# A change to a kernel

A Trainium2 kernel in Tile for eight cores. Each change is traced through the code before it is run; then its result is given, and at the end why.

## The inputs

From the reference program:

~~~python
D_MODEL = 1024
BATCH = 1
SEQ = 4096
DEPTH = 1
N_META = 16
GRID_W = 64
HEAD_DIM = 64
N_Q_HEADS = 8
N_KV_HEADS = 2
GQA_GROUP = N_Q_HEADS // N_KV_HEADS
ATTN_WIDTH = N_Q_HEADS * HEAD_DIM
KV_WIDTH = N_KV_HEADS * HEAD_DIM
FOURIER_GROUPS = 8
FOURIER_GROUP_DIM = 64
FOURIER_WIDTH = FOURIER_GROUPS * FOURIER_GROUP_DIM
MIX_WIDTH = FOURIER_WIDTH + ATTN_WIDTH
IN_WIDTH = 2 * FOURIER_WIDTH + ATTN_WIDTH + 2 * KV_WIDTH + ATTN_WIDTH
SPLIT_POINTS = (FOURIER_WIDTH, 2 * FOURIER_WIDTH, 2 * FOURIER_WIDTH + ATTN_WIDTH,
                2 * FOURIER_WIDTH + ATTN_WIDTH + KV_WIDTH,
                2 * FOURIER_WIDTH + ATTN_WIDTH + 2 * KV_WIDTH)
Q_BLOCK = 128
ROPE_THETA = 10000.0
AXIS_ROT_DIM = HEAD_DIM // 2
AXIS_N_FREQ = AXIS_ROT_DIM // 2
EPS = 1e-6
kernel_name = "hymba_fnet_axial_gqa_encoder"
_drawn_inputs = setup_float32
def setup_float32(seed: int = 0) -> dict:
    key = jax.random.key(0)
    ks = jax.random.split(key, 10)
    f32 = jnp.float32
    x = jax.random.normal(ks[0], (BATCH, SEQ, D_MODEL), f32)
    meta_tokens = jax.random.normal(ks[1], (N_META, D_MODEL), f32)
    norm_g = 1.0 + 0.05 * jax.random.normal(ks[2], (DEPTH, D_MODEL), f32)
    w_in = jax.random.normal(ks[3], (DEPTH, D_MODEL, IN_WIDTH), f32) * D_MODEL ** -0.5
    w_fmix = jax.random.normal(ks[4], (DEPTH, FOURIER_GROUPS, FOURIER_GROUP_DIM, FOURIER_GROUP_DIM), f32) * FOURIER_GROUP_DIM ** -0.5
    b_fmix = 0.02 * jax.random.normal(ks[5], (DEPTH, FOURIER_GROUPS, FOURIER_GROUP_DIM), f32)
    q_norm_g = 1.0 + 0.05 * jax.random.normal(ks[6], (DEPTH, HEAD_DIM), f32)
    k_norm_g = 1.0 + 0.05 * jax.random.normal(ks[7], (DEPTH, HEAD_DIM), f32)
    w_out = jax.random.normal(ks[8], (DEPTH, MIX_WIDTH, D_MODEL), f32) * MIX_WIDTH ** -0.5
    final_g = 1.0 + 0.05 * jax.random.normal(ks[9], (D_MODEL,), f32)
    return {"x": x, "meta_tokens": meta_tokens, "norm_g": norm_g, "w_in": w_in,
            "w_fmix": w_fmix, "b_fmix": b_fmix, "q_norm_g": q_norm_g, "k_norm_g": k_norm_g,
            "w_out": w_out, "final_g": final_g}
def setup_float32(seed=0):
    import zlib
    import numpy as np
    out = dict(_drawn_inputs(seed))
    spreads = {}
    factors = {'meta_tokens': 3.13, 'norm_g': 2.687, 'b_fmix': 6.819, 'q_norm_g': 8.0, 'k_norm_g': 8.0}
    for name, (base, spread) in spreads.items():
        noise = np.random.default_rng([zlib.crc32(name.encode()), seed]).standard_normal(out[name].shape)
        drawn = base * np.exp(spread * noise) if base else spread * noise
        out[name] = __import__('jax').numpy.asarray(drawn.astype(out[name].dtype))
    for name, factor in factors.items():
        out[name] = (out[name] * factor).astype(out[name].dtype)
    return out
def setup_inputs():
    return {k: jnp.asarray(v).astype(jnp.bfloat16) for k, v in setup_float32(0).items()}
~~~

## The kernel

This version passes the check below.

~~~python
import contextlib
import numpy as np
import concourse.bass as bass
import concourse.tile as tile
from concourse import mybir
F32 = mybir.dt.float32
F16 = mybir.dt.float16
BF16 = mybir.dt.bfloat16
AF = mybir.ActivationFunctionType
ALU = mybir.AluOpType
AX = mybir.AxisListType
P = 128
NC = 8
L = 4112
META = 16
TOK = 4096
D = 1024
MY = TOK // NC
EPS = 1e-6
CORES = [list(range(NC))]
PADF = 16
KW = 272
SHIFT = 73.0
L_LO = 7e-33
L_HI = 1e38
A_HI = 6e4
def input_shard_spec():
    return {}
def _dft_tables():
    n = np.concatenate([META + np.arange(2048), np.arange(META)])
    k = 1 + 256 * np.arange(NC)[:, None] + np.arange(KW)[None, :]
    k = k.reshape(-1)
    ph = (n[:, None].astype(np.int64) * k[None, :]) % L
    th = 2.0 * np.pi * ph / L
    wc = np.ones(len(n))
    wc[n == 2056] = 0.5
    wc[n > 2056] = 0.0
    ws = np.ones(len(n))
    ws[n > 2056] = 0.0
    c = np.zeros((17 * P, NC * KW), np.float16)
    s = np.zeros((17 * P, NC * KW), np.float16)
    c[: len(n)] = (np.cos(th) * wc[:, None]).astype(np.float16)
    s[: len(n)] = (np.sin(th) * ws[:, None]).astype(np.float16)
    t = np.stack([c, s], 0).reshape(2, 17, P, NC, KW)
    return np.ascontiguousarray(t.transpose(3, 2, 1, 0, 4))
def _channel_tables():
    c = np.arange(64)
    C = np.cos(2 * np.pi * np.outer(c, np.arange(33)) / 64) / 32.0
    S = np.sin(2 * np.pi * np.outer(c, np.arange(1, 32)) / 64) / 32.0
    cs = np.zeros((P, 128))
    for g in range(2):
        cs[64 * g:64 * g + 64, 33 * g:33 * g + 33] = C
        cs[64 * g:64 * g + 64, 66 + 31 * g:66 + 31 * g + 31] = S
    rt = np.zeros((P, 128))
    sc = 32.0 / np.sqrt(L * 64.0)
    for g in range(2):
        b = 64 * g
        rt[b + 0, 33 * g] = sc
        rt[b + 32, 33 * g + 32] = sc
        for m in range(1, 32):
            rt[b + m, 33 * g + m] = sc
            rt[b + 64 - m, 33 * g + m] = sc
            rt[b + m, 66 + 31 * g + m - 1] = -sc
            rt[b + 64 - m, 66 + 31 * g + m - 1] = sc
    flip = rt.copy()
    flip[:, 66:] *= -1
    return cs.astype(np.float16), np.concatenate([rt, flip], 1).astype(np.float32)
def _rope_tables():
    r = np.arange(NC)[:, None]
    i = np.arange(256)[None, :]
    j = np.concatenate([3840 - 256 * r + i, 256 * r + i], 1).reshape(-1)
    row = (j // 64 - 32).astype(np.float32)
    col = (j % 64 - 32).astype(np.float32)
    fr = (1.0 / (10000.0 ** (np.arange(16, dtype=np.float32) * 2.0 / 32))).astype(np.float32)
    ang = np.concatenate([row[:, None] * fr, col[:, None] * fr], -1)
    t = np.concatenate([np.cos(ang), np.sin(ang)], -1).astype(np.float32)
    return np.ascontiguousarray(t.reshape(NC, 4, P, 64).transpose(0, 2, 1, 3))
def _perm_tables():
    I = np.eye(P)
    m = np.zeros((P, 64))
    for n in range(16):
        m[n, n] = 1
        m[n, 16 + n] = 1 if n else 0
        m[n, 32 + n] = 1
        if n:
            m[16 + 16 - n, n] = 1
            m[16 + 16 - n, 16 + n] = -1
    for h in range(15):
        m[32 + h, 49 + h] = 1
    return np.concatenate([I, m], 1).astype(np.float16)
def kernel(tc, ins, outs):
    nc = tc.nc
    out = outs[0]
    x = ins["x"]
    w_in = ins["w_in"]
    tabs_d = nc.inline_tensor(_dft_tables(), name="dft_tab")
    cs_np, rt_np = _channel_tables()
    cs_d = nc.inline_tensor(cs_np, name="chan_tab")
    rt_d = nc.inline_tensor(rt_np, name="mix_tab")
    rope_d = nc.inline_tensor(_rope_tables(), name="rope_tab")
    perm_d = nc.inline_tensor(_perm_tables(), name="perm_tab")
    es = contextlib.ExitStack()
    with es:
        per = es.enter_context(tc.sbuf_pool(name="per", bufs=1))
        psum = es.enter_context(tc.psum_pool(name="ps", bufs=1))
        def ps_st(dt=F32, shape=(P, 512)):
            return psum.tile(list(shape), dt, name="st", tag="st", bufs=3)
        def ps_mx(dt=F32, shape=(P, 1024)):
            return psum.tile(list(shape), dt, name="mx", tag="mx", bufs=2)
        def ps_pv(dt=F32, shape=(P, 512)):
            return psum.tile(list(shape), dt, name="pv", tag="pv", bufs=1)
        x_own = per.tile([P, 4, D], BF16, name="x_own")
        kt_pay = per.tile([P, 1024], F16, name="kt_pay")
        kt_all = per.tile([P, NC, 1024], F16, name="kt_all")
        v_pay = per.tile([P, 520], F16, name="v_pay")
        v_all = per.tile([P, NC, 520], F16, name="v_all")
        a_pay = per.tile([P, 1024], F16, name="a_pay")
        a_all = per.tile([P, NC, 1024], F16, name="a_all")
        a_meta = per.tile([P, 512], F16, name="a_meta")
        kt_meta = per.tile([P, 2, P], F16, name="kt_meta")
        v_meta = per.tile([P, 2, 65], F16, name="v_meta")
        perm = per.tile([P, 192], F16, name="perm")
        q_tok = [[per.tile([P, 4, P], F16, name=f"q_tok{b}{kv}") for kv in range(2)] for b in range(4)]
        qT = [[per.tile([P, 512], F16, name=f"qT{b}{kv}") for kv in range(2)] for b in range(4)]
        gateT = [per.tile([P, 512], F16, name=f"gate{j}") for j in range(8)]
        mixF = gateT[0:4]
        gf = per.tile([P, D], BF16, name="gf")
        ones = per.tile([P, 1], F16, name="ones")
        bfm = per.tile([P, 4], BF16, name="bfm")
        bfm32 = per.tile([P, 4], F32, name="bfm32")
        wmix = per.tile([P, 2, 4, P], F16, name="wmix")
        neghalf = per.tile([P, 64], F32, name="neghalf")
        ident = perm[:, 0:128]
        mid = tc.sbuf_pool(name="mid", bufs=1, side="right", reuse_waits="tile")
        midp = mid.__enter__()
        tabs = midp.tile([P, 17, 2, KW], F16, name="tabs")
        def rstd_of(dst, ssq, n, inv):
            np_ = dst.shape[0]
            nc.vector.tensor_scalar(out=dst, in0=ssq, scalar1=inv, scalar2=EPS, op0=ALU.mult, op1=ALU.add)
            nc.gpsimd.tensor_tensor(out=dst, in0=dst, in1=neghalf[0:np_, 0:n], op=ALU.pow)
        QO = (0, 64)
        MO = (64, 0)
        nmt = [per.tile([P, P], F16, name=f"nmt{i}") for i in range(2)]
        def put_rows(nm, q, m):
            qa = ps_mx(F16, (P, 2048))
            nc.tensor.transpose(qa[:, 0:P], nm[:], ident)
            nc.vector.tensor_tensor(out=q[m:m + 4, :].rearrange("p (a b) -> p a b", a=4),
                                    in0=qa[m:m + 4, 0:P].unsqueeze(1).to_broadcast([4, 4, P]),
                                    in1=ident[m:m + 4, m:m + 4].unsqueeze(2).to_broadcast([4, 4, P]), op=ALU.mult)
        def guess_steps(u):
            qb, kv = u // 2, u % 2
            mxp = per.tile([P, 4], F32, name="mxg", tag="mxg", bufs=3)
            q, nm = qT[qb][kv], nmt[kv]
            m = MO[kv]
            o = kv * 512
            def chunk(h):
                mt = ps_mx()
                lhs = q[:, h * P:(h + 1) * P]
                nc.tensor.matmul(mt[:, 0:512], lhs, kt_pay[:, o:o + 512], start=True, stop=True)
                nc.tensor.matmul(mt[:, 512:1024], lhs, kt_all[:, :, o:o + 64], start=True, stop=True)
                nc.vector.tensor_reduce(out=mxp[:, h:h + 1], in_=mt[:], axis=AX.X, op=ALU.max)
            def last():
                nc.vector.tensor_scalar(out=nm[:, m:m + 4], in0=mxp[:], scalar1=-1.0, scalar2=-SHIFT, op0=ALU.mult, op1=ALU.add)
                put_rows(nm, q, m)
            return [lambda h=h: chunk(h) for h in range(4)] + [last]
        def max_steps(u):
            qb, kv = u // 2, u % 2
            mxp = per.tile([P, 4, 5], F32, name="mxp", tag="mxp", bufs=2)
            q, nm = qT[qb][kv], nmt[kv]
            m = MO[kv]
            def chunk(h, c):
                mt = ps_mx()
                for i in range(2):
                    nc.tensor.matmul(mt[:, 512 * i:512 * i + 512], q[:, h * P:(h + 1) * P],
                                     kt_all[:, 2 * c + i, kv * 512:kv * 512 + 512], start=True, stop=True)
                nc.vector.tensor_reduce(out=mxp[:, h, c:c + 1], in_=mt[:], axis=AX.X, op=ALU.max)
            def meta():
                mt = ps_mx()
                for h in range(4):
                    nc.tensor.matmul(mt[:, 16 * h:16 * h + 16], q[:, h * P:(h + 1) * P], kt_meta[:, kv, 0:16],
                                     start=True, stop=True)
                nc.vector.tensor_reduce(out=mxp[:, :, 4:5], in_=mt[:, 0:64].rearrange("p (a b) -> p a b", b=16), axis=AX.X, op=ALU.max)
                nc.vector.tensor_reduce(out=nm[:, m:m + 4].unsqueeze(2), in_=mxp[:], axis=AX.X, op=ALU.max, negate=True)
            return [lambda: nc.vector.memset(q[m:m + 4, :], 0.0)] + [
                lambda h=h, c=c: chunk(h, c) for h in range(4) for c in range(4)] + [meta, lambda: put_rows(nm, q, m)]
        lsum = per.tile([P, 8, 4], F32, name="lsum")
        lok = per.tile([P, 8, 4], F32, name="lok")
        aok = per.tile([P, 8, 1], F32, name="aok")
        mixes = {}
        def attend(u, fill, exact=False):
            qb, kv = u // 2, u % 2
            pv = ps_pv()
            pend = []
            fill = list(fill)
            nf = len(fill)
            done = 0
            def do_pv(pT, b):
                for h in range(4):
                    rhs = v_all[:, b // 4, (b % 4) * 130 + kv * 65:(b % 4) * 130 + kv * 65 + 65] if b < 32 else v_meta[:, kv, :]
                    nc.tensor.matmul(pv[:, 65 * h:65 * h + 65], pT[:, h * P:(h + 1) * P], rhs,
                                     start=b == 0 and h == 0, stop=b == 32, skip_group_check=True)
            for b in range(33):
                st = ps_st()
                lhsT = kt_all[:, b // 4, kv * 512 + (b % 4) * P:kv * 512 + (b % 4 + 1) * P] if b < 32 else kt_meta[:, kv, :]
                nc.tensor.matmul(st[:], lhsT, qT[qb][kv][:], start=True, stop=True)
                pT = per.tile([P, 512], BF16, name="pT", tag="pT", bufs=6)
                nc.scalar.activation(out=pT[:], in_=st[:], func=AF.Exp)
                pend.append((pT, b))
                if len(pend) > 2:
                    do_pv(*pend.pop(0))
                while done < nf and done < (b - 1) * nf / 29.0:
                    fill[done]()
                    done += 1
            for p_ in pend:
                do_pv(*p_)
            for f in fill[done:]:
                f()
            rc = per.tile([P, 4], F32, name="rc", tag="rc", bufs=2)
            att = per.tile([P, 4, 64], F16, name="att", tag="att", bufs=2)
            pv3 = pv[:, 0:260].rearrange("p (a b) -> p a b", b=65)
            nc.vector.reciprocal(rc[:].unsqueeze(2), pv3[:, :, 64:65])
            nc.vector.tensor_tensor(out=att[:], in0=pv3[:, :, 0:64],
                                    in1=rc[:].unsqueeze(2).to_broadcast([P, 4, 64]), op=ALU.mult)
            if not exact:
                nc.vector.tensor_copy(lsum[:, u, :].unsqueeze(2), pv3[:, :, 64:65])
            mA = per.tile([P, 256], F16, name="mixA", tag=f"mixA{kv}", bufs=2)
            mixes[u] = mA
            def close():
                pt = ps_st(F16, (P, 1024))
                af = att[:].rearrange("p h c -> p (h c)")
                for j in range(2):
                    nc.tensor.transpose(pt[:, j * P:(j + 1) * P], af[:, j * P:(j + 1) * P], ident)
                for j in range(2):
                    nc.vector.tensor_tensor(out=mA[:, j * P:(j + 1) * P], in0=pt[:, j * P:(j + 1) * P],
                                            in1=gateT[4 + 2 * kv + j][:, qb * P:(qb + 1) * P], op=ALU.mult)
                if not exact:
                    fin_ok = per.tile([P, 256], F16, name="fin_ok", tag="fin_ok", bufs=2)
                    af = att[:].rearrange("p h c -> p (h c)")
                    nc.vector.tensor_scalar(out=fin_ok[:], in0=af, scalar1=A_HI, scalar2=None, op0=ALU.is_le)
                    nc.vector.scalar_tensor_tensor(out=fin_ok[:], in0=af, scalar=-A_HI, in1=fin_ok[:], op0=ALU.is_ge, op1=ALU.mult)
                    nc.vector.tensor_reduce(out=aok[:, u, :], in_=fin_ok[:], axis=AX.X, op=ALU.min)
            return close
        with tc.sbuf_pool(name="pro", bufs=1) as pro:
            pid = nc.sync.partition_id()
            xv = x[0]
            xm = pro.tile([47, D], BF16, name="xm")
            wkv = pro.tile([P, 8, 256], BF16, name="wkv")
            wq = pro.tile([P, 8, 512], BF16, name="wq")
            wf = pro.tile([P, 8, 512], BF16, name="wf")
            wfg = pro.tile([P, 8, 512], BF16, name="wfg")
            wv = w_in[0].rearrange("(o p) e -> p o e", p=P)
            g_sb = pro.tile([P, 8], BF16, name="g_sb")
            g32 = pro.tile([P, 8], F32, name="g32")
            gq = pro.tile([P, 64], BF16, name="gq")
            gk = pro.tile([P, 64], BF16, name="gk")
            rope = pro.tile([P, 4, 64], F32, name="rope")
            cs = pro.tile([P, 128], F16, name="cs")
            rt = pro.tile([P, 256], F32, name="rt")
            wbd = pro.tile([P, 4, P], F32, name="wbd")
            wfm = pro.tile([P, 4, 64], BF16, name="wfm")
            ld = nc.sync.dma_start
            for b in range(4):
                ld(out=x_own[:, b, :], in_=xv[bass.ds(pid * 256 + (b - 2) * P, P) if b > 1 else bass.ds(pid * (-256) + 3840 + b * P, P), :])
                if b == 0:
                    ld(out=g_sb[:], in_=ins["norm_g"][0].rearrange("(o p) -> p o", p=P))
                    ld(out=perm[:], in_=perm_d[:])
            ld(out=wkv[:], in_=wv[:, :, 1536:1792])
            ld(out=rope[:], in_=rope_d[bass.ds(pid, 1)].rearrange("o p b c -> p (o b) c"))
            ld(out=gk[:], in_=ins["k_norm_g"][0].partition_broadcast(P))
            ld(out=gq[:], in_=ins["q_norm_g"][0].partition_broadcast(P))
            ld(out=wq[:], in_=wv[:, :, 1024:1536])
            ld(out=xm[0:16, :], in_=ins["meta_tokens"][:, :])
            ld(out=xm[16:32, :], in_=xv[4080:4096, :])
            ld(out=xm[32:47, :], in_=xv[bass.ds(pid * (-256) + 3825, 15), :])
            ld(out=wf[:], in_=wv[:, :, 0:512])
            ld(out=wfg[:], in_=wv[:, :, 512:1024])
            wag = pro.tile([P, 8, 512], BF16, name="wag")
            ld(out=wag[:], in_=wv[:, :, 1792:2304])
            ld(out=cs[:], in_=cs_d[:])
            ld(out=rt[:], in_=rt_d[:])
            ld(out=bfm[:], in_=ins["b_fmix"][0].rearrange("(j g) d -> (g d) j", g=2))
            for gg in range(2):
                ld(out=wfm[64 * gg:64 * gg + 64, :, :], in_=ins["w_fmix"][0].rearrange("(j g) c d -> g c j d", g=2)[gg])
            warm = pro.tile([P, 512], F16, name="warm", tag="fe")
            nc.vector.memset(warm[:], 0.0)
            wps = ps_pv()
            for _ in range(20):
                nc.tensor.matmul(wps[:], warm[:, 0:128], warm[:], start=True, stop=True)
            v_pay4 = v_pay[:].rearrange("p (b k c) -> p b k c", b=4, k=2)
            k_tok = pro.tile([P, 4, 2, P], F16, name="k_tok")
            kmt = pro.tile([16, 2, P], F16, name="kmt")
            nc.gpsimd.memset(neghalf[:], -0.5)
            nc.gpsimd.memset(ones[:], 1.0)
            nc.vector.memset(k_tok[:], 0.0)
            nc.vector.memset(kmt[:], 0.0)
            for kv in range(2):
                nc.vector.memset(k_tok[:, :, kv, MO[kv]:MO[kv] + 4], 1.0)
                nc.vector.memset(kmt[:, kv, MO[kv]:MO[kv] + 4], 1.0)
                nc.gpsimd.memset(nmt[kv][:], 0.0)
            nc.gpsimd.memset(v_pay4[:, :, :, 64:65], 1.0)
            nc.gpsimd.memset(kt_meta[:], 0.0)
            nc.gpsimd.memset(v_meta[:], 0.0)
            nc.gpsimd.memset(v_meta[0:16, :, 64:65], 1.0)
            for b in range(4):
                for kv in range(2):
                    nc.vector.memset(q_tok[b][kv][:], 0.0)
            nc.gpsimd.memset(a_meta[:], 0.0)
            nc.gpsimd.memset(wbd[:], 0.0)
            def norm_rows(dst, src, np_):
                junk = pro.tile([P, D], F16, name="junk", tag="junk", bufs=1)
                ssq = pro.tile([P, 1], F32, name="ssq", tag="ssq", bufs=8)
                nc.scalar.activation(out=junk[0:np_], in_=src, func=AF.Square, accum_out=ssq[0:np_])
                rstd_of(ssq[0:np_], ssq[0:np_], 1, 1.0 / D)
                nc.vector.tensor_scalar_mul(dst, src, ssq[0:np_])
            u_own = pro.tile([P, 4, D], F16, name="u_own", tag="u")
            for b in range(4):
                norm_rows(u_own[:, b, :], x_own[:, b, :], P)
            nc.vector.tensor_copy(g32[:], g_sb[:])
            uT = pro.tile([P, 8, 2, 272], F16, name="uT")
            for d in range(8):
                pt = ps_st(F16, (P, 1024))
                for b in range(4):
                    nc.tensor.transpose(pt[:, b * P:(b + 1) * P], u_own[:, b, d * P:(d + 1) * P], ident)
                pv_ = pt[:, 0:512].rearrange("p (s c) -> p s c", s=2)
                if d % 2 == 0:
                    nc.vector.tensor_scalar_mul(uT[:, d, :, 16:272], pv_, g32[:, d:d + 1])
                else:
                    nc.scalar.activation(out=uT[:, d, :, 16:272], in_=pv_, func=AF.Copy, scale=g32[:, d:d + 1])
            def ublk(d, b):
                return uT[:, d, b // 2, 16 + (b % 2) * P:16 + (b % 2 + 1) * P]
            rk_t = pro.tile([P, 4, 4, 32], F32, name="rk_t")
            rq_t = pro.tile([P, 4, 4, 32], F32, name="rq_t")
            for (g, t, s) in ((gk, rk_t, 1.0), (gq, rq_t, 0.125)):
                gv = g[:].rearrange("p (i t) -> p t i", t=2)
                for k, (a, c) in enumerate(((0, 0), (1, 1), (0, 1), (1, 0))):
                    nc.vector.scalar_tensor_tensor(
                        out=t[:, :, k, :], in0=rope[:, :, 32 * c:32 * c + 32], scalar=s,
                        in1=gv[:, a:a + 1, :].to_broadcast([P, 4, 32]), op0=ALU.mult, op1=ALU.mult)
            ccx = contextlib.ExitStack()
            cc = ccx.enter_context(tc.collective(replica_groups=CORES, shared_outs=[kt_all[:], v_all[:], a_all[:]], sems=3))
            kvp = ps_mx()
            kvp4 = kvp[:].rearrange("p (b c) -> p b c", b=4)
            for b in range(4):
                for d in range(8):
                    nc.tensor.matmul(kvp4[:, b, :], ublk(d, b), wkv[:, d, :], start=d == 0, stop=d == 7)
            ksq = pro.tile([P, 512], F32, name="ksq", tag="qsq", bufs=1)
            kms = pro.tile([P, 8], F32, name="kms")
            nc.scalar.activation(out=ksq[:].rearrange("p (b c) -> p b c", b=4), in_=kvp4[:, :, 0:128], func=AF.Square)
            nc.vector.tensor_reduce(out=kms[:], in_=ksq[:].rearrange("p (h c) -> p h c", c=64), axis=AX.X, op=ALU.add)
            rstd_of(kms[:], kms[:], 8, 1.0 / 64)
            def rope_apply(dst, src, tab, nb, nh, tag):
                sv = src.rearrange("p b (h i t) -> p t b h i", h=nh, t=2)
                for o in range(2):
                    te = []
                    for k in (2 * o, 2 * o + 1):
                        tk = pro.tile([P, 256], F32, name=f"tk{k % 2}", tag=f"tk{k % 2}", bufs=1)
                        tk = tk[:].rearrange("p (b h i) -> p b h i", b=nb, h=nh)
                        for h in range(nh if nh < nb else 1):
                            if nh < nb:
                                nc.vector.tensor_tensor(out=tk[:, :, h], in0=sv[:, k % 2, :, h], in1=tab[:, :, k, :], op=ALU.mult)
                            else:
                                nc.vector.tensor_tensor(out=tk[:, 0], in0=sv[:, k % 2, 0],
                                                        in1=tab[:, 0, k, :].unsqueeze(1).to_broadcast([P, nh, 32]), op=ALU.mult)
                        te.append(tk)
                    nc.vector.tensor_tensor(out=dst[:, :, :, 32 * o:32 * o + 32], in0=te[0], in1=te[1],
                                            op=ALU.add if o else ALU.subtract)
            kr = pro.tile([P, 512], F32, name="kr", tag="qr", bufs=1)
            kr = kr[:].rearrange("p (b h c) -> p b h c", b=4, h=2)
            rope_apply(kr, kvp4[:, :, 0:128], rk_t, 4, 2, "k")
            kms3 = kms[:].rearrange("p (b h) -> p b h", h=2)
            for kv in range(2):
                nc.vector.tensor_tensor(out=k_tok[:, :, kv, QO[kv]:QO[kv] + 64], in0=kr[:, :, kv, :],
                                        in1=kms3[:, :, kv:kv + 1].to_broadcast([P, 4, 64]), op=ALU.mult)
            nc.scalar.activation(out=v_pay4[:, :, :, 0:64], in_=kvp4[:, :, 128:256].rearrange("p b (k c) -> p b k c", k=2), func=AF.Copy)
            def q_proj(b):
                qp = ps_st()
                for d in range(8):
                    nc.tensor.matmul(qp[:], ublk(d, b), wq[:, d, :], start=d == 0, stop=d == 7)
                return qp
            def q_post(b, qp):
                qsq = pro.tile([P, 512], F32, name="qsq", tag="qsq", bufs=1)
                qms = pro.tile([P, 8], F32, name="qms", tag="qms", bufs=2)
                nc.scalar.activation(out=qsq[:], in_=qp[:], func=AF.Square)
                nc.vector.tensor_reduce(out=qms[:], in_=qsq[:].rearrange("p (h c) -> p h c", c=64), axis=AX.X, op=ALU.add)
                rstd_of(qms[:], qms[:], 8, 1.0 / 64)
                qr = pro.tile([P, 512], F32, name="qr", tag="qr", bufs=1)
                qr = qr[:].rearrange("p (o h c) -> p o h c", o=1, h=8)
                rope_apply(qr, qp[:].unsqueeze(1), rq_t[:, b:b + 1], 1, 8, "q")
                for kv in range(2):
                    nc.vector.tensor_tensor(out=q_tok[b][kv][:, :, QO[kv]:QO[kv] + 64], in0=qr[:, 0, 4 * kv:4 * kv + 4, :],
                                            in1=qms[:, 4 * kv:4 * kv + 4].unsqueeze(2).to_broadcast([P, 4, 64]), op=ALU.mult)
            def q_trans(b):
                for kv in range(2):
                    qtp = ps_st(F16, (P, 1024))
                    for h in range(4):
                        nc.tensor.transpose(qtp[:, h * P:(h + 1) * P], q_tok[b][kv][:, h, :], ident)
                    nc.scalar.activation(out=qT[b][kv][:], in_=qtp[:, 0:512], func=AF.Copy)
            qps = [q_proj(0), q_proj(1)]
            ktp = ps_pv(F16, (P, 1024))
            for kv in range(2):
                for b in range(4):
                    nc.tensor.transpose(ktp[:, kv * 512 + b * P:kv * 512 + (b + 1) * P], k_tok[:, b, kv, :], ident)
            nc.vector.tensor_copy(kt_pay[:], ktp[:])
            kt_inc = cc.remote_dma_broadcast_einops(kt_all[:], kt_pay[:], remote_sem=cc.sems[0], repeat="R p f -> S p R f")
            v_inc = cc.remote_dma_broadcast_einops(v_all[:], v_pay[:], remote_sem=cc.sems[1], repeat="R p f -> S p R f")
            nc.vector.tensor_copy(tabs[0:1, 0, 0, 0:1], kt_pay[0:1, 0:1])
            def gate_pair(j):
                pg = ps_mx()
                w = wfg if j < 4 else wag
                for jj in range(2):
                    c = (j + jj) % 4
                    for d in range(8):
                        nc.tensor.matmul(pg[:, jj * 512:jj * 512 + 512], w[:, d, c * P:c * P + P], uT[:, d, :, 16:272],
                                         start=d == 0, stop=d == 7)
                    nc.scalar.activation(out=gateT[j + jj][:], in_=pg[:, jj * 512:jj * 512 + 512], func=AF.Silu)
            qps.append(q_proj(2))
            gate_pair(0)
            um = pro.tile([47, D], F16, name="um")
            norm_rows(um[:], xm[:], 47)
            q_post(0, qps[0])
            umT = pro.tile([P, 8, 64], F16, name="umT")
            pm = ps_pv()
            for d in range(8):
                nc.tensor.matmul(pm[:, d * 64:(d + 1) * 64], um[:, d * P:(d + 1) * P], perm[0:47, 128:192], start=True, stop=True)
            nc.vector.tensor_tensor(out=umT[:], in0=pm[:].rearrange("p (a b) -> p a b", b=64),
                                    in1=g32[:].unsqueeze(2).to_broadcast([P, 8, 64]), op=ALU.mult)
            eT = pro.tile([P, 8, 272], F16, name="eT")
            oT = pro.tile([P, 8, 272], F16, name="oT")
            nc.scalar.activation(out=uT[:, :, 0, 1:16], in_=umT[:, :, 49:64], func=AF.Copy)
            for d2 in range(2):
                ds_ = slice(4 * d2, 4 * d2 + 4)
                nc.vector.tensor_tensor(out=eT[:, ds_, 0:256], in0=uT[:, ds_, 1, 16:272], in1=uT[:, ds_, 0, 256:0:-1], op=ALU.add)
                nc.vector.tensor_tensor(out=oT[:, ds_, 0:256], in0=uT[:, ds_, 1, 16:272], in1=uT[:, ds_, 0, 256:0:-1], op=ALU.subtract)
            nc.gpsimd.tensor_copy(eT[:, :, 256:272], umT[:, :, 0:16])
            nc.gpsimd.tensor_copy(oT[:, :, 256:272], umT[:, :, 16:32])
            q_post(1, qps[1])
            qps.append(q_proj(3))
            gate_pair(2)
            q_trans(0)
            kvm = ps_pv()
            for d in range(8):
                nc.tensor.matmul(kvm[0:16, 0:256], umT[:, d, 32:48], wkv[:, d, :], start=d == 0, stop=d == 7)
            kmsm = pro.tile([16, 2], F32, name="kmsm")
            ksqm = pro.tile([16, 128], F32, name="ksqm")
            nc.scalar.activation(out=ksqm[:], in_=kvm[0:16, 0:128], func=AF.Square)
            nc.vector.tensor_reduce(out=kmsm[:], in_=ksqm[:].rearrange("p (h c) -> p h c", c=64), axis=AX.X, op=ALU.add)
            rstd_of(kmsm[:], kmsm[:], 2, 1.0 / 64)
            km1 = pro.tile([16, 2, 2, 32], F32, name="km1")
            for kv in range(2):
                nc.vector.tensor_tensor(out=km1[:, kv], in0=kvm[0:16, 64 * kv:64 * kv + 64].rearrange("p (i t) -> p t i", t=2),
                                        in1=gk[0:16, :].rearrange("p (i t) -> p t i", t=2), op=ALU.mult)
                nc.vector.tensor_scalar_mul(kmt[:, kv, QO[kv]:QO[kv] + 64], km1[:, kv].rearrange("p t i -> p (t i)"), kmsm[:, kv:kv + 1])
            nc.scalar.activation(out=v_meta[0:16, :, 0:64], in_=kvm[0:16, 128:256].rearrange("p (k c) -> p k c", k=2), func=AF.Copy)
            feT = pro.tile([P, 4, 272], F16, name="feT", tag="fe")
            foT = pro.tile([P, 4, 272], F16, name="foT")
            for j in range(4):
                pf = ps_mx()
                for d in range(8):
                    nc.tensor.matmul(pf[:, 0:272], wf[:, d, j * P:(j + 1) * P], eT[:, d, :], start=d == 0, stop=d == 7)
                for d in range(8):
                    nc.tensor.matmul(pf[:, 512:784], wf[:, d, j * P:(j + 1) * P], oT[:, d, :], start=d == 0, stop=d == 7)
                nc.vector.tensor_copy(feT[:, j, :], pf[:, 0:272])
                nc.scalar.activation(out=foT[:, j, :], in_=pf[:, 512:784], func=AF.Copy)
            for nb in range(3):
                m = P if nb < 2 else 16
                pa = ps_st()
                for j in range(4):
                    nc.tensor.matmul(pa[0:m, 66 * j:66 * j + 66], feT[:, j, nb * P:nb * P + m], cs[:, 0:66], start=True, stop=True)
                for j in range(4):
                    nc.tensor.matmul(pa[0:m, 264 + 62 * j:264 + 62 * j + 62], foT[:, j, nb * P:nb * P + m], cs[:, 66:128], start=True, stop=True)
                dst = a_pay[:, nb * 512:nb * 512 + 512] if nb < 2 else a_meta[0:16, :]
                nc.scalar.activation(out=dst, in_=pa[0:m, :], func=AF.Copy)
            a_inc = cc.remote_dma_broadcast_einops(a_all[:], a_pay[:], remote_sem=cc.sems[2], repeat="R p f -> S p R f")
            q_trans(1)
            q_post(2, qps[2])
            q_post(3, qps[3])
            ktm = ps_pv(F16, (P, 1024))
            for kv in range(2):
                nc.tensor.transpose(ktm[:, kv * 16:kv * 16 + 16], kmt[:, kv, :], perm[0:16, 0:16])
            nc.vector.tensor_copy(kt_meta[:, :, 0:16], ktm[:, 0:32].rearrange("p (a b) -> p a b", a=2))
            for gg in range(2):
                nc.gpsimd.tensor_copy(wbd[64 * gg:64 * gg + 64, :, 64 * gg:64 * gg + 64], wfm[64 * gg:64 * gg + 64, :, :])
            cc.wait_inc(cc.sems[0], kt_inc, acquire=[kt_all[:]])
            cc.wait_inc(cc.sems[1], v_inc, acquire=[v_all[:]])
            nc.vector.tensor_copy(bfm32[:], bfm[:])
            ld(out=tabs[:], in_=tabs_d[bass.ds(pid, 1)].rearrange("o p a b c -> p (o a) b c"))
            ld(out=gf[:], in_=ins["final_g"][:].partition_broadcast(P))
            def gates():
                for j in (4, 5, 6, 7):
                    pg = ps_st()
                    w = wfg if j < 4 else wag
                    for d in range(8):
                        nc.tensor.matmul(pg[:], w[:, d, (j % 4) * P:(j % 4 + 1) * P], uT[:, d, :, 16:272], start=d == 0, stop=d == 7)
                        if d % 4 == 3 and d < 7:
                            yield
                    nc.scalar.activation(out=gateT[j][:], in_=pg[:], func=AF.Silu)
                    if j in (4, 6):
                        q_trans(2 + (j - 4) // 2)
                    yield
                for j in range(4):
                    pw = ps_st()
                    for s_ in range(2):
                        nc.tensor.matmul(pw[:, s_ * P:s_ * P + P], rt[:, s_ * P:s_ * P + P], wbd[:, j, :], start=True, stop=True)
                    nc.scalar.activation(out=wmix[:, :, j, :], in_=pw[:, 0:256].rearrange("p (s c) -> p s c", s=2), func=AF.Copy)
                yield
            def fft_main():
                yu = pro.tile([P, 4, D], F16, name="yu", tag="u")
                ysb = [yu[:, b, 0:512].rearrange("p (j c) -> p j c", j=4) for b in range(3)]
                k0s = (0, P, KW - P)
                for kb in range(3):
                    py = ps_mx()
                    ksl = slice(k0s[kb], k0s[kb] + P)
                    for i in range(17):
                        src = a_all[:, i // 2, (i % 2) * 512:(i % 2) * 512 + 512] if i < 16 else a_meta[:]
                        nc.tensor.matmul(py[:, 0:264], tabs[:, i, 0, ksl], src[:, 0:264],
                                         start=i == 0, stop=i == 16, skip_group_check=True)
                        nc.tensor.matmul(py[:, 264:512], tabs[:, i, 1, ksl], src[:, 264:512],
                                         start=False, stop=i == 16, skip_group_check=True)
                        if i % 4 == 3:
                            yield kb == 2 and i == 15
                    nc.scalar.activation(out=ysb[kb][:, :, 0:66], in_=py[:, 0:264].rearrange("p (j c) -> p j c", c=66), func=AF.Copy)
                    nc.vector.tensor_copy(ysb[kb][:, :, 66:128], py[:, 264:512].rearrange("p (j c) -> p j c", c=62))
                def tail(j):
                    yT = yu[:, j, 512:512 + KW]
                    pt = ps_mx(F16, (P, 2048))
                    for kb in (2, 0, 1):
                        nc.tensor.transpose(pt[:, k0s[kb]:k0s[kb] + P], ysb[kb][:, j, :], ident)
                    nc.scalar.activation(out=yT, in_=pt[:, 0:KW], func=AF.Copy)
                    yield
                    po = ps_mx()
                    nc.tensor.matmul(po[:, 0:256], wmix[:, 1, j, :], yT[:, 255::-1], start=True, stop=True)
                    nc.tensor.matmul(po[:, 256:512], wmix[:, 0, j, :], yT[:, 15:271], start=True, stop=True)
                    nc.vector.scalar_tensor_tensor(out=mixF[j][:], in0=po[:, 0:512], scalar=bfm32[:, j:j + 1], in1=gateT[j][:],
                                                   op0=ALU.add, op1=ALU.mult)
                tails = [tail(j) for j in range(4)]
                for j in range(5):
                    if j < 4:
                        next(tails[j])
                    if j > 0:
                        next(tails[j - 1], None)
                    yield True
            work = iter(guess_steps(0) + guess_steps(1))
            for _ in gates():
                f = next(work, None)
                if f:
                    f()
            cc.wait_inc(cc.sems[2], a_inc, acquire=[a_all[:]])
            ccx.close()
            for f in work:
                f()
            gen = fft_main()
            fill0 = [lambda: next(gen, None) for _ in range(18)]
            for n_, f in enumerate(guess_steps(2)):
                fill0.insert(3 * n_ + 2, f)
            close0 = attend(0, fill0)
        mid.__exit__(None, None, None)
        late = es.enter_context(tc.sbuf_pool(name="late", bufs=1, reuse_waits="tile"))
        fin = es.enter_context(tc.sbuf_pool(name="fin", bufs=1, side="right", reuse_waits="tile"))
        wout = late.tile([P, 8, D], BF16, name="wout")
        nc.sync.dma_start(out=wout[:], in_=ins["w_out"][0].rearrange("(o p) e -> p o e", p=P))
        every = [fin.tile([P, NC, D + PADF], BF16, name=f"every{b}") for b in range(4)]
        hout = late.tile([P, 2, D + PADF], BF16, name="hout")
        nc.gpsimd.memset(hout[:, :, D:D + PADF], 0.0)
        dhi = out[0][2048:4096].rearrange("(r b p) d -> b p r d", r=NC, p=P)
        dlo = out[0][0:2048].rearrange("(r b p) d -> b p r d", r=NC, p=P)
        dst = [dhi[0][:, ::-1, :], dhi[1][:, ::-1, :], dlo[0], dlo[1]]
        def run_attention(exact, qbs, close=None):
            with tc.collective(replica_groups=CORES, shared_outs=[every[b][:] for b in qbs], sems=len(qbs)) as oc:
                def finish_steps(qb, mixA):
                    st = {}
                    tsl = slice(qb * P, (qb + 1) * P)
                    def proj(es_):
                        if "po" not in st:
                            st["po"] = ps_mx()
                        po = st["po"]
                        if qb == 3 and es_[0] == 0:
                            for hf in range(2):
                                nc.tensor.matmul(po[:, hf * 512:hf * 512 + 512], ident, x_own[:, qb, hf * 512:hf * 512 + 512],
                                                 start=True, stop=False, skip_group_check=True)
                        for e in es_:
                            lhs = mixF[e][:, tsl] if e < 4 else mixA[(e - 4) // 2][:, (e % 2) * P:(e % 2 + 1) * P]
                            for hf in range(2):
                                nc.tensor.matmul(po[:, hf * 512:hf * 512 + 512], lhs, wout[:, e, hf * 512:hf * 512 + 512],
                                                 start=e == 0 and qb < 3, stop=e == 7, skip_group_check=True)
                    def post():
                        po = st["po"]
                        if qb < 3:
                            hs = late.tile([P, D], F32, name="hs", tag="hs", bufs=2)
                            nc.vector.tensor_tensor(out=hs[:], in0=po[:], in1=x_own[:, qb, :], op=ALU.add)
                        else:
                            hs = po
                        junk = late.tile([P, D], BF16, name="junk2", tag="junk2", bufs=1)
                        ssq = late.tile([P, 1], F32, name="ssq2", tag="ssq2", bufs=2)
                        nc.scalar.activation(out=junk[:], in_=hs[:], func=AF.Square, accum_out=ssq[:])
                        rstd_of(ssq[:], ssq[:], 1, 1.0 / D)
                        ho = hout[:, qb % 2, :]
                        nc.vector.scalar_tensor_tensor(out=ho[:, 0:D], in0=hs[:], scalar=ssq[:], in1=gf[:], op0=ALU.mult, op1=ALU.mult)
                        st["inc"] = oc.remote_dma_broadcast_einops(every[qb][:], ho, remote_sem=oc.sems[qb - qbs[0]], repeat="R p f -> S p R f")
                    def write():
                        oc.wait_inc(oc.sems[qb - qbs[0]], st["inc"], acquire=[every[qb][:]])
                        nc.sync.dma_start(out=dst[qb], in_=every[qb][:, :, 0:D])
                    return proj, post, write
                def merge(a, b):
                    r = []
                    n = max(len(a), len(b))
                    for i in range(n):
                        r += a[i:i + 1] + b[i:i + 1]
                    return r
                extra = []
                for u in range(2 * qbs[0] + (close is not None), 2 * qbs[-1] + 2):
                    qb = u // 2
                    if exact:
                        for f in max_steps(u):
                            f()
                    steps = guess_steps(u + 2) if u < 6 and not exact else []
                    pre = ([close] if close else []) + extra
                    extra = []
                    if u == 2 * qbs[-1] + 1:
                        pA = [mixes[u - 1], None]
                        proj, post, write = finish_steps(qb, pA)
                        pre += [lambda: proj([0, 1, 2, 3]), lambda: proj([4, 5])]
                    close = attend(u, merge(pre, steps), exact)
                    if u % 2 == 1 and qb != qbs[-1]:
                        pj, ps_, wr = finish_steps(qb, [mixes[u - 1], mixes[u]])
                        extra = [lambda pj=pj: pj([0, 1, 2, 3]), lambda pj=pj: pj([4, 5, 6, 7]), ps_, wr]
                close()
                pA[1] = mixes[2 * qbs[-1] + 1]
                proj([6, 7])
                if not exact:
                    nc.vector.tensor_scalar(out=lok[:], in0=lsum[:], scalar1=L_LO, scalar2=None, op0=ALU.is_ge)
                    nc.vector.scalar_tensor_tensor(out=lok[:], in0=lsum[:], scalar=L_HI, in1=lok[:], op0=ALU.is_le, op1=ALU.mult)
                    nc.vector.tensor_tensor(out=lok[:], in0=lok[:], in1=aok[:].to_broadcast([P, 8, 4]), op=ALU.mult)
                    nc.vector.tensor_reduce(out=hout[:, 1, D:D + 4], in_=lok[:].rearrange("p (a b) c -> p a (b c)", b=2),
                                            axis=AX.X, op=ALU.min)
                post()
                write()
        run_attention(False, [0, 1, 2, 3], close0)
        okmin = late.tile([P, 5], F16, name="okmin")
        flag = late.tile([1, 5], mybir.dt.int32, name="flag")
        eok = every[3][:, :, D:D + 4]
        nc.vector.tensor_reduce(out=okmin[:, 0:4], in_=eok.rearrange("p r c -> p c r"), axis=AX.X, op=ALU.min)
        nc.vector.tensor_reduce(out=okmin[:, 4:5], in_=okmin[:, 0:4], axis=AX.X, op=ALU.min)
        pf = ps_st()
        nc.tensor.matmul(pf[0:1, 0:5], ones[:], okmin[:], start=True, stop=True)
        nc.vector.tensor_copy(flag[:], pf[0:1, 0:5])
        good = nc.values_load(flag[0:1, 4:5], min_val=0, max_val=P)
        with tc.If(good < P):
            for b in range(4):
                good_b = nc.values_load(flag[0:1, b:b + 1], min_val=0, max_val=P)
                with tc.If(good_b < P):
                    run_attention(True, [b])
~~~

## The check

Each version is built for the chip and then run in the instruction-level simulator with its race detector on. The run must end, and the outputs must be finite and agree with the reference within bounds. A version can fail by a data race, a semaphore race, a deadlock, NaN or inf, wrong values, a read of memory that it has not written, or a refusal by the build. The simulator fills memory that was never written with NaN and refuses most reads of bytes that still belong to an earlier tile. Tile gives a tile its slot at its first write; tiles of one tag take their slots in the order in which the code first writes them, while other ready work may be reordered; a deadlock over slots is found when the kernel is built.

## Change 1, to the kernel above

~~~diff
--- before.py
+++ after.py
@@ -134,10 +134,9 @@
         mid = tc.sbuf_pool(name="mid", bufs=1, side="right", reuse_waits="tile")
         midp = mid.__enter__()
         tabs = midp.tile([P, 17, 2, KW], F16, name="tabs")
-        def rstd_of(dst, ssq, n, inv):
-            np_ = dst.shape[0]
-            nc.vector.tensor_scalar(out=dst, in0=ssq, scalar1=inv, scalar2=EPS, op0=ALU.mult, op1=ALU.add)
-            nc.gpsimd.tensor_tensor(out=dst, in0=dst, in1=neghalf[0:np_, 0:n], op=ALU.pow)
+        def rstd_of(dst, msq):
+            np_, n = dst.shape
+            nc.gpsimd.scalar_tensor_tensor(out=dst, in0=msq, scalar=EPS, in1=neghalf[0:np_, 0:n], op0=ALU.add, op1=ALU.pow)
         QO = (0, 64)
         MO = (64, 0)
         nmt = [per.tile([P, P], F16, name=f"nmt{i}") for i in range(2)]
@@ -309,8 +308,8 @@
             def norm_rows(dst, src, np_):
                 junk = pro.tile([P, D], F16, name="junk", tag="junk", bufs=1)
                 ssq = pro.tile([P, 1], F32, name="ssq", tag="ssq", bufs=8)
-                nc.scalar.activation(out=junk[0:np_], in_=src, func=AF.Square, accum_out=ssq[0:np_])
-                rstd_of(ssq[0:np_], ssq[0:np_], 1, 1.0 / D)
+                nc.scalar.activation(out=junk[0:np_], in_=src, func=AF.Square, scale=1.0 / 32, accum_out=ssq[0:np_])
+                rstd_of(ssq[0:np_], ssq[0:np_])
                 nc.vector.tensor_scalar_mul(dst, src, ssq[0:np_])
             u_own = pro.tile([P, 4, D], F16, name="u_own", tag="u")
             for b in range(4):
@@ -345,9 +344,9 @@
                     nc.tensor.matmul(kvp4[:, b, :], ublk(d, b), wkv[:, d, :], start=d == 0, stop=d == 7)
             ksq = pro.tile([P, 512], F32, name="ksq", tag="qsq", bufs=1)
             kms = pro.tile([P, 8], F32, name="kms")
-            nc.scalar.activation(out=ksq[:].rearrange("p (b c) -> p b c", b=4), in_=kvp4[:, :, 0:128], func=AF.Square)
+            nc.scalar.activation(out=ksq[:].rearrange("p (b c) -> p b c", b=4), in_=kvp4[:, :, 0:128], func=AF.Square, scale=0.125)
             nc.vector.tensor_reduce(out=kms[:], in_=ksq[:].rearrange("p (h c) -> p h c", c=64), axis=AX.X, op=ALU.add)
-            rstd_of(kms[:], kms[:], 8, 1.0 / 64)
+            rstd_of(kms[:], kms[:])
             def rope_apply(dst, src, tab, nb, nh, tag):
                 sv = src.rearrange("p b (h i t) -> p t b h i", h=nh, t=2)
                 for o in range(2):
@@ -380,9 +379,9 @@
             def q_post(b, qp):
                 qsq = pro.tile([P, 512], F32, name="qsq", tag="qsq", bufs=1)
                 qms = pro.tile([P, 8], F32, name="qms", tag="qms", bufs=2)
-                nc.scalar.activation(out=qsq[:], in_=qp[:], func=AF.Square)
+                nc.scalar.activation(out=qsq[:], in_=qp[:], func=AF.Square, scale=0.125)
                 nc.vector.tensor_reduce(out=qms[:], in_=qsq[:].rearrange("p (h c) -> p h c", c=64), axis=AX.X, op=ALU.add)
-                rstd_of(qms[:], qms[:], 8, 1.0 / 64)
+                rstd_of(qms[:], qms[:])
                 qr = pro.tile([P, 512], F32, name="qr", tag="qr", bufs=1)
                 qr = qr[:].rearrange("p (o h c) -> p o h c", o=1, h=8)
                 rope_apply(qr, qp[:].unsqueeze(1), rq_t[:, b:b + 1], 1, 8, "q")
@@ -442,9 +441,9 @@
                 nc.tensor.matmul(kvm[0:16, 0:256], umT[:, d, 32:48], wkv[:, d, :], start=d == 0, stop=d == 7)
             kmsm = pro.tile([16, 2], F32, name="kmsm")
             ksqm = pro.tile([16, 128], F32, name="ksqm")
-            nc.scalar.activation(out=ksqm[:], in_=kvm[0:16, 0:128], func=AF.Square)
+            nc.scalar.activation(out=ksqm[:], in_=kvm[0:16, 0:128], func=AF.Square, scale=0.125)
             nc.vector.tensor_reduce(out=kmsm[:], in_=ksqm[:].rearrange("p (h c) -> p h c", c=64), axis=AX.X, op=ALU.add)
-            rstd_of(kmsm[:], kmsm[:], 2, 1.0 / 64)
+            rstd_of(kmsm[:], kmsm[:])
             km1 = pro.tile([16, 2, 2, 32], F32, name="km1")
             for kv in range(2):
                 nc.vector.tensor_tensor(out=km1[:, kv], in0=kvm[0:16, 64 * kv:64 * kv + 64].rearrange("p (i t) -> p t i", t=2),
@@ -565,7 +564,7 @@
         dlo = out[0][0:2048].rearrange("(r b p) d -> b p r d", r=NC, p=P)
         dst = [dhi[0][:, ::-1, :], dhi[1][:, ::-1, :], dlo[0], dlo[1]]
         def run_attention(exact, qbs, close=None):
-            with tc.collective(replica_groups=CORES, shared_outs=[every[b][:] for b in qbs], sems=len(qbs)) as oc:
+            with tc.collective(replica_groups=CORES, shared_outs=[every[b][:] for b in qbs], sems=len(qbs) + 1) as oc:
                 def finish_steps(qb, mixA):
                     st = {}
                     tsl = slice(qb * P, (qb + 1) * P)
@@ -591,14 +590,23 @@
                             hs = po
                         junk = late.tile([P, D], BF16, name="junk2", tag="junk2", bufs=1)
                         ssq = late.tile([P, 1], F32, name="ssq2", tag="ssq2", bufs=2)
-                        nc.scalar.activation(out=junk[:], in_=hs[:], func=AF.Square, accum_out=ssq[:])
-                        rstd_of(ssq[:], ssq[:], 1, 1.0 / D)
+                        nc.scalar.activation(out=junk[:], in_=hs[:], func=AF.Square, scale=1.0 / 32, accum_out=ssq[:])
+                        rstd_of(ssq[:], ssq[:])
                         ho = hout[:, qb % 2, :]
-                        nc.vector.scalar_tensor_tensor(out=ho[:, 0:D], in0=hs[:], scalar=ssq[:], in1=gf[:], op0=ALU.mult, op1=ALU.mult)
-                        st["inc"] = oc.remote_dma_broadcast_einops(every[qb][:], ho, remote_sem=oc.sems[qb - qbs[0]], repeat="R p f -> S p R f")
+                        cuts = [0, D + PADF] if qb != qbs[-1] else [0, 512, D + PADF]
+                        st["inc"] = []
+                        for n, (a, b) in enumerate(zip(cuts, cuts[1:])):
+                            e = min(b, D)
+                            nc.vector.scalar_tensor_tensor(out=ho[:, a:e], in0=hs[:, a:e], scalar=ssq[:], in1=gf[:, a:e],
+                                                           op0=ALU.mult, op1=ALU.mult)
+                            sem = oc.sems[qb - qbs[0] + n]
+                            inc = oc.remote_dma_broadcast_einops(every[qb][:, :, a:b], ho[:, a:b], remote_sem=sem, repeat="R p f -> S p R f")
+                            st["inc"].append((sem, inc, a, b))
                     def write():
-                        oc.wait_inc(oc.sems[qb - qbs[0]], st["inc"], acquire=[every[qb][:]])
-                        nc.sync.dma_start(out=dst[qb], in_=every[qb][:, :, 0:D])
+                        for sem, inc, a, b in st["inc"]:
+                            oc.wait_inc(sem, inc, acquire=[every[qb][:, :, a:b]])
+                            e = min(b, D)
+                            nc.sync.dma_start(out=dst[qb][:, :, a:e], in_=every[qb][:, :, a:e])
                     return proj, post, write
                 def merge(a, b):
                     r = []
~~~

### Trace

1. The hunks, in order.
   - `rstd_of` loses its Vector instruction and its `n, inv` arguments. One GpSimd `scalar_tensor_tensor` remains, reading `msq` and `neghalf[0:np_, 0:n]` and writing `dst`.
   - `norm_rows`: `scale=1.0 / 32` on the Square that fills `junk` and `ssq`.
   - K path: `scale=0.125` on the Square into `ksq`; `kms` is [P, 8].
   - `q_post`: the same for `qsq` and `qms` [P, 8].
   - Meta keys: the same for `ksqm` and `kmsm` [16, 2].
   - `run_attention`: `sems=len(qbs) + 1`.
   - `post` and `write`: the last block of `qbs` goes out in two column pieces, each with its own semaphore, wait and output DMA; other blocks go in one piece.

2. Is the arithmetic of `rstd_of` unchanged? Before, it was (ssq·inv + EPS)^-0.5. Now ACTIVATE computes func(scale·in + bias), so Square with scale 1/32 gives x²/1024. The accumulator output sums 1024 columns, which is the mean with D = 1024. For heads, 0.125² = 1/64, and the reduce runs over c = 64. All of these scales are powers of two, so no rounding is lost by them. The new instruction computes (msq add EPS) pow -0.5. The order is right: `op0` takes the scalar, `op1` takes `in1`. Values agree.

3. Does every caller match the new signature? `norm_rows` passes `ssq[0:np_]`, shape [128, 1] or [47, 1]; `kms[:]` and `qms[:]` are [128, 8]; `kmsm[:]` is [16, 2]; `ssq[:]` in `post` is [128, 1]. `np_, n = dst.shape` unpacks each, and n ≤ 8 lies within `neghalf`'s 64 columns. All five calls were changed to two arguments, and no call with four is left.

4. Is the scale present at every Square that feeds a call? Five Squares feed `rstd_of`: `junk`, `ksq`, `qsq`, `ksqm`, `junk2`. Each has its scale in the diff. `junk` is fp16 and is only discarded; its values become smaller by 1024, so its range is safer. The accumulator output is fp32.

5. Are the operands legal for GpSimd? `msq`, `neghalf` and `dst` are fp32 SBUF tiles: `ssq`, `kms`, `qms`, `kmsm`. None is PSUM, so the rule that GpSimd cannot touch PSUM is kept. In the `qb == 3` path `hs` is `po` in PSUM, but only ScalarE and VectorE read it. Is `scalar_tensor_tensor` with `ALU.pow` accepted on GpSimd? The previous code runs `pow` there as `tensor_tensor`; the fused form appears elsewhere only on Vector. The Trainium skill does not say that it is refused, nor that it is offered. This point stays open and is the main doubt about the build.

6. What happens to ordering now that a Vector step is gone? For `kms`, Vector's reduce writes, GpSimd reads and writes in place, then Vector reads. For `ssq`, ScalarE writes the accumulator, GpSimd updates it, Vector reads. Every handover crosses engines through a tile, and Tile derives those semaphores from recorded accesses. `neghalf` is filled by `nc.gpsimd.memset(neghalf[:], -0.5)`, written before the first `norm_rows` call. Each Q7 core reads the same sixteen partitions it filled, so the hazard of another core's stale partitions does not arise. In-place use has the same pattern and dtype on both sides.

7. The semaphores, by hand. With `qbs = [0, 1, 2, 3]` there are five.
   - qb = 0: cuts [0, 1040], n = 0, `oc.sems[0]`.
   - qb = 2: `oc.sems[2]`.
   - qb = 3: cuts [0, 512, 1040], n = 0 takes `sems[3]`, n = 1 takes `sems[4]`.

   In an exact run with `qbs = [2]` there are two, and qb = 2 takes `sems[0]` and `sems[1]`. The index never passes the end, and no semaphore has two broadcasts. Could a wait be met by the other piece's increments? The DMA page warns of exactly that where two transfers in flight share one semaphore; here `st["inc"]` pairs each `sem` with its own `inc`, so the wait on piece one cannot be filled by piece two.

8. The column ranges. Piece one: a = 0, b = 512, e = 512. Piece two: a = 512, b = 1040, e = min(1040, 1024) = 1024. Vector writes `ho[:, 0:512]` and `ho[:, 512:1024]`; the broadcasts send 512 and 528 columns. Together they cover all of `every[qb]`. Output DMAs write columns 0:512 and 512:1024 of `dst[qb]`, each once; for qb = 0 the single DMA is 0:1024 as before. The second DMA's source shape [128, 8, 512] equals its destination shape. The local `b`, `e`, `n` live in `post` and `write` only, while `proj` has its own `e`.

9. Does the first broadcast race with the second Vector write? It reads columns 0:512 of `ho`; the write touches 512:1024. Disjoint bytes. On the receivers, core R's pieces land at R·1040 + 0 and R·1040 + 512, disjoint too. The output DMA for piece one reads `every[3][:, :, 0:512]` while peers may still write 512:1040; again no byte is shared. Each read follows `oc.wait_inc(sem, inc, acquire=[every[qb][:, :, a:b]])` for its own range. How the builder treats an acquire over part of a shared output is not in the printed lines.

10. The check columns D:D+4. `tensor_reduce(out=hout[:, 1, D:D + 4])` comes before `post()`, and the second piece sends 512:1040, so the flags travel there. `eok` reads `every[3][:, :, D:D + 4]` after `write()`, whose second wait acquired 512:1040. Columns 1028:1040 come from the `hout` memset. Nothing unwritten is sent. The reuse of `hout[:, 1]` after qb = 1's broadcast is still ordered by recorded accesses.

11. PSUM and pools. At qb = 3, Vector reads `po[:, 0:512]` and then `po[:, 512:1024]`, after ScalarE's Square over the tile; `ssq` comes from that Square, so the chain ScalarE, GpSimd, Vector holds the two apart in each bank. No new tile or tag exists, so no slot order changes. The waits at the end are in issue order, piece one then piece two, and neither broadcast depends on a wait in `write`, so no cycle forms.

12. Weighing. Values, semaphores, column coverage and ordering all close on printed lines. Two places rest on the builder: the GpSimd fused `pow` and the partial `acquire` and broadcast slices. The riskiest new access is the output DMA of piece one while piece two is in flight, closed by the separate semaphore and the `a:b` acquire. The forecast is a pass, with a build refusal of the GpSimd instruction as the chief alternative.

Verdict before the run: it passes the check (chance of passing: 75 in 100).

### Result

The version was refused by the build.

~~~text
ValueError: I-245: Engine Pool is invalid for TensorScalarPtr instruction. Must be DVE. A scalar_tensor_tensor runs only on the Vector engine (DVE), and the compiler refuses the program. Use nc.vector.scalar_tensor_tensor
~~~

## Trying a fix

Step 5 left this point open. Error I-245 says that engine Pool cannot run TensorScalarPtr, the form a scalar_tensor_tensor takes. The only such call outside nc.vector is the changed line of rstd_of, nc.gpsimd.scalar_tensor_tensor with ALU.add and ALU.pow, which serves all five callers. The repair must add EPS and then raise to -0.5 without that form. Moving the call to nc.vector would put back the Vector step that the change removed, with a pow that no printed Vector line uses. Two GpSimd tensor_tensor calls keep the work there. The EPS operand needs no new tile: n is at most 8, so neghalf's 64 columns can hold -0.5 in 0:32 and EPS in 32:64.

~~~diff
--- before.py
+++ after.py
@@ -137,5 +137,6 @@
         def rstd_of(dst, msq):
             np_, n = dst.shape
-            nc.gpsimd.scalar_tensor_tensor(out=dst, in0=msq, scalar=EPS, in1=neghalf[0:np_, 0:n], op0=ALU.add, op1=ALU.pow)
+            nc.gpsimd.tensor_tensor(out=dst, in0=msq, in1=neghalf[0:np_, 32:32 + n], op=ALU.add)
+            nc.gpsimd.tensor_tensor(out=dst, in0=dst, in1=neghalf[0:np_, 0:n], op=ALU.pow)
         QO = (0, 64)
         MO = (64, 0)
@@ -289,5 +290,6 @@
             k_tok = pro.tile([P, 4, 2, P], F16, name="k_tok")
             kmt = pro.tile([16, 2, P], F16, name="kmt")
-            nc.gpsimd.memset(neghalf[:], -0.5)
+            nc.gpsimd.memset(neghalf[:, 0:32], -0.5)
+            nc.gpsimd.memset(neghalf[:, 32:64], EPS)
             nc.gpsimd.memset(ones[:], 1.0)
             nc.vector.memset(k_tok[:], 0.0)
~~~

The refused form is gone; both calls are fp32 tensor_tensor on SBUF tiles, as the passing kernel's pow was. Both halves of neghalf are written before the first caller, no space is added, and each step stays on its own partitions. The refusal may have hidden a fault in the split send: the sliced broadcasts of every[qb] and their partial acquires have not been run. The byte ranges and semaphores are disjoint, so a pass is likelier. Chance of passing: 77 in 100.

The patched version passed the check.

The pass confirms that two GpSimd `tensor_tensor` calls are accepted and give values within bounds. It also confirms that the split sends and partial acquires hold in the same version, though no run tested either hunk alone; the patched version was not run on a chip. The patch cures the fault for the check. It gives up the fusion into one GpSimd instruction and keeps the Vector step out. No other printed line needs mending.

## Why change 1 failed

The rule that decides the case comes from the build: it accepts an opcode per engine, and a `scalar_tensor_tensor` belongs to Vector alone, whichever ALU operations it carries and whatever the data. Before the change, the multiply and add stood in a Vector `tensor_scalar` and only the power in a GpSimd `tensor_tensor`, so no refused pair of opcode and engine stood in the kernel.

On a chip. The build refuses this version, so no program exists and nothing reaches a chip.

The trace in hindsight. Step 5 asked the right question, "Is `scalar_tensor_tensor` with `ALU.pow` accepted on GpSimd?", and left it open, yet step 12 still forecast a pass, which the verdict put at 75 in 100. The legality of `pow` on GpSimd was shown by the earlier `nc.gpsimd.tensor_tensor`; the legality of the fused opcode was not. The printed code gave a warning: every other `scalar_tensor_tensor` is `nc.vector.scalar_tensor_tensor`, and the old helper had put its scalar part on Vector. That is a hint, not proof; knowledge of the builder's engine rule settles it.

The recounts in steps 2, 7 and 8 agree with the code, and the patched version keeps the scales, semaphores and column ranges as the change set them.

To carry over. When a change fuses instructions or moves an opcode to GpSimd, check that this opcode itself is accepted on that engine. An ALU operation such as `pow` working there in a `tensor_tensor` does not show that `scalar_tensor_tensor` is allowed.
